# A change to a kernel

A Trainium2 kernel in Tile for eight cores. Each change is traced through the code before it is run; then its result is given, and at the end why.

## The inputs

From the reference program:

~~~python
D_MODEL = 1024
BATCH = 1
SEQ = 256
DEPTH = 2
GRID_W = 64
CTX_LEN = 256
RMS_EPS = 1e-6
N_MOD = 9
D_FF = 2816
POOL_WINDOWS = (2, 4, 8, 16)
POOL_GROUPS = len(POOL_WINDOWS)
POOL_DIM = D_MODEL // 2
POOL_GROUP_DIM = POOL_DIM // POOL_GROUPS
MLA_HEADS = D_MODEL // 128
QK_NOPE_DIM = 64
QK_ROPE_DIM = 32
QK_HEAD_DIM = QK_NOPE_DIM + QK_ROPE_DIM
V_HEAD_DIM = 64
Q_LORA_RANK = 768
KV_LORA_RANK = 256
ROPE_AXIS_DIM = QK_ROPE_DIM // 2
ROPE_THETA = 10000.0
ATTN_SCALE = 1.0 / math.sqrt(QK_HEAD_DIM)
QBLOCK = 128
AB_IN_DIM = POOL_DIM + Q_LORA_RANK + KV_LORA_RANK + QK_ROPE_DIM
AB_OUT_DIM = POOL_DIM + MLA_HEADS * V_HEAD_DIM
CONV_DIM = D_MODEL
CONV_WIDTH = 3
N_EVEN = (DEPTH + 1) // 2
N_ODD = DEPTH // 2
kernel_name = 'hybrid_pool_mla_shortconv_dit_block'
_drawn_inputs = setup_float32
def setup_float32(seed: int = 0) -> dict:
    key = jax.random.key(0)
    ks = jax.random.split(key, 24)
    def nrm(k, shape, scale):
        return jax.random.normal(k, shape, jnp.float32) * scale
    D, F = D_MODEL, D_FF
    return {
        'x': nrm(ks[0], (BATCH, SEQ, D), 1.0),
        'c': nrm(ks[1], (BATCH, D), 1.0),
        'ctx': nrm(ks[2], (BATCH, CTX_LEN, D), 1.0),
        'c_ctx': nrm(ks[3], (D,), 1.0),
        'norm_g': 1.0 + nrm(ks[4], (DEPTH, 3, D), 0.02),
        'w_mod': nrm(ks[5], (DEPTH, D, N_MOD * D), 0.5 * D ** -0.5),
        'b_mod': nrm(ks[6], (DEPTH, N_MOD * D), 0.02),
        'ffn_w_gate': nrm(ks[7], (DEPTH, 2, D, F), D ** -0.5),
        'ffn_w_up': nrm(ks[8], (DEPTH, 2, D, F), D ** -0.5),
        'ffn_w_down': nrm(ks[9], (DEPTH, 2, F, D), F ** -0.5),
        'ab_w_in': nrm(ks[10], (N_EVEN, D, AB_IN_DIM), D ** -0.5),
        'pool_w': nrm(ks[11], (N_EVEN, POOL_GROUPS, POOL_GROUP_DIM, POOL_GROUP_DIM), POOL_GROUP_DIM ** -0.5),
        'pool_scale': 1.0 + nrm(ks[12], (N_EVEN, POOL_DIM), 0.1),
        'q_norm_g': 1.0 + nrm(ks[13], (N_EVEN, Q_LORA_RANK), 0.02),
        'w_uq': nrm(ks[14], (N_EVEN, Q_LORA_RANK, MLA_HEADS * QK_HEAD_DIM), Q_LORA_RANK ** -0.5),
        'kv_norm_g': 1.0 + nrm(ks[15], (N_EVEN, KV_LORA_RANK), 0.02),
        'w_ukv': nrm(ks[16], (N_EVEN, KV_LORA_RANK, MLA_HEADS * (QK_NOPE_DIM + V_HEAD_DIM)), KV_LORA_RANK ** -0.5),
        'ab_w_out': nrm(ks[17], (N_EVEN, AB_OUT_DIM, D), AB_OUT_DIM ** -0.5),
        'conv_w_in': nrm(ks[18], (N_ODD, D, 3 * CONV_DIM), D ** -0.5),
        'conv_w': nrm(ks[19], (N_ODD, CONV_WIDTH, CONV_DIM), CONV_WIDTH ** -0.5),
        'conv_w_out': nrm(ks[20], (N_ODD, CONV_DIM, D), CONV_DIM ** -0.5),
        'final_norm_g': 1.0 + nrm(ks[21], (D,), 0.02),
    }
def setup_float32(seed=0):
    import zlib
    import numpy as np
    out = dict(_drawn_inputs(seed))
    spreads = {}
    factors = {'ctx': 4.654,
     'norm_g': 3.898,
     'q_norm_g': 8.0,
     'w_uq': 2.669,
     'kv_norm_g': 8.0,
     'final_norm_g': 2.765}
    for name, (base, spread) in spreads.items():
        noise = np.random.default_rng([zlib.crc32(name.encode()), seed]).standard_normal(out[name].shape)
        drawn = base * np.exp(spread * noise) if base else spread * noise
        out[name] = __import__('jax').numpy.asarray(drawn.astype(out[name].dtype))
    for name, factor in factors.items():
        out[name] = (out[name] * factor).astype(out[name].dtype)
    return out
def setup_inputs():
    return {k: jnp.asarray(v).astype(jnp.bfloat16) for k, v in setup_float32(0).items()}
~~~

## The kernel

This version passes the check below. Parts that the changes do not touch are left out, as marked.

~~~python
import math
import numpy as np
import ml_dtypes
from concourse import mybir
import concourse.bass as bass
BF = mybir.dt.bfloat16
FH = mybir.dt.float16
F32 = mybir.dt.float32
I32 = mybir.dt.int32
AF = mybir.ActivationFunctionType
ALU = mybir.AluOpType
AX = mybir.AxisListType
GROUPS = [list(range(8))]
ALL = ("core_a", "core_b", "hbm")
EPS = 1e-6
SCALE = 1.0 / math.sqrt(96.0)
FB = 2
W1, W2, WM = 16, 8, 12
T = 16
def input_shard_spec():
    return {
        "x": (None, ALL, None),
# ... lines 23 to 36 left out
def _perm():
    return np.array([32 * R + 16 * h + t for h in range(2) for R in range(8) for t in range(T)])
def _rope():
    tok = np.arange(256)
    f = np.power(np.float32(10000.0), -np.arange(0, 16, 2, dtype=np.float32) / np.float32(16))
    ar = (tok // 64)[:, None].astype(np.float32) * f
    ac = (tok % 64)[:, None].astype(np.float32) * f
    cos = np.concatenate([np.cos(ar), np.cos(ar), np.cos(ac), np.cos(ac)], 1)
    sin = np.concatenate([np.sin(ar), np.sin(ar), np.sin(ac), np.sin(ac)], 1)
    return cos.astype(np.float32), sin.astype(np.float32)
# ... lines 47 to 58 left out
    return np.repeat(out, 2, axis=0).reshape(8, 2, 128, 256).transpose(0, 2, 1, 3).astype(ml_dtypes.bfloat16)
def kernel(tc, ins, outs):
    E = mybir.EngineType
    with tc.manual_schedule(engines={E.PE, E.DVE, E.Activation, E.Pool, E.SP}):
        _body(tc, ins, outs)
def _body(tc, ins, outs):
    nc = tc.nc
    out = outs[0]
    P = 128
# ... lines 68 to 71 left out
    two = np.tile(np.eye(32), (2, 2))
    sel_d = nc.inline_tensor(np.concatenate([np.tile(np.eye(T), (8, 1)), np.concatenate([two, 0 * two], 0)], 1).astype(bf), name="c_sel")
# ... lines 74 to 76 left out
    tabs_d = nc.inline_tensor(np.ascontiguousarray(np.concatenate([qt, kt], 1)), name="c_tabs")
    hi = float(np.float32(EPS).astype(bf))
    with tc.sbuf_pool(name="sb", bufs=1) as sb, tc.psum_pool(name="ps", bufs=1) as pp:
        V, A, TE, G = nc.vector, nc.scalar, nc.tensor, nc.gpsimd
        def tile(shape, dt, name):
            return sb.tile(list(shape), dt, name=name)
        def rot(shape, dt, name, bufs=2):
            return sb.tile(list(shape), dt, name=name, tag=name, bufs=bufs)
        def ptile(shape, dt, tag):
            return pp.tile(list(shape), dt, name="ps_" + tag, tag=tag, bufs=2 if tag in "gu" else 1)
        def after(dma, ins_):
            tc.add_manual_dep(dma.ins, ins_.ins.name, mybir.DependencyInfo(mybir.DependencyClass.Sync, mybir.DependencyReason.DATA), reason="pace")
        shared = []
        def rtile(shape, dt, name):
            t = tile(shape, dt, name)
            shared.append(t)
            return t
        NMOD = (32, 64, 24, 24, 24, 24)
        r_mod = [rtile([P, 8, n], F32, f"r_mod{i}") for i, n in enumerate(NMOD)]
        NU, NR = 14, 14
        r_u = [rtile([P, 8, 8, T], FH, f"r_u{i}") for i in range(NU)]
        r_p = [[rtile([P, 512], FH, f"r_p{i}_{n}") for n in range(2)] for i in range(NR)]
        r_zq = [rtile([96, 8, P], FH, f"r_zq{h}") for h in range(2)]
        r_kv = [rtile([P, 8, 3, n * T], FH, f"r_kv{n}{i}") for i, n in ((0, 2), (1, 1), (2, 1))]
        r_ss = rtile([P, 8, 2], F32, "r_ss")
        r_fin = [rtile([P, 1024], BF, f"r_fin{h}") for h in range(2)]
        nsem = 6 + NU + 2 * NR + 2 + 3 + 1 + 2
        junk = tile([P, 256], BF, "junk")
        V.memset(junk[:, 0:1], 0.0)
        epsl = tile([2, 2 * P], BF, "epsl")
        V.memset(epsl[:, 0:P], EPS - hi)
        V.memset(epsl[0:1, 0:P], hi)
        V.memset(epsl[:, P:2 * P], 1.0)
# ... lines 110 to 117 left out
        A.dma_start(out=cc2[:, 1:2], in_=ins["c_ctx"][:].rearrange("(p o) -> p o", o=1))
# ... lines 119 to 122 left out
        def load_mod(w, l, k, c0, c1, step=1024):
            for c in range(c0, c1, step):
                nc.sync.dma_start(out=w[:, c:c + step], in_=ins["w_mod"][l, :, k * 3072 + c:k * 3072 + c + step])
        ident = tile([P, P], BF, "ident")
        A.activation(out=junk[:, 1:2], in_=junk[:, 0:1], func=AF.Silu)
        A.dma_start(out=ident[:], in_=ident_d[:, :])
        load_mod(wm0[0], 0, 0, 0, 2048)
# ... lines 130 to 134 left out
        A.activation(out=scf[:], in_=cc2[:], func=AF.Silu)
        sel = tile([P, 80], BF, "sel")
        def load_ffn(l, i, dd=512, pairs=""):
            wg = rot([P, 8, 352], BF, "wg", FB)
            wu = rot([P, 8, 352], BF, "wu", FB)
            wd = rot([P, 3, 1024], BF, "wd", FB)
            def gen():
                for w, src in ((wg, "ffn_w_gate"), (wu, "ffn_w_up")):
                    name = "gu"[w is wu]
                    cuts = [(q, 2) for q in range(0, 8, 2)] if name in pairs else [(q, 1) for q in range(8)]
                    if name == "u" and pairs == "U":
                        cuts = ((0, 2), (2, 2), (4, 1), (5, 1), (6, 1), (7, 1))
                    for q, kk in cuts:
                        yield nc.sync.dma_start(out=w[:, q:q + kk, :],
                                                in_=ins[src][l, i, q * P:(q + kk) * P, :].rearrange("(k p) f -> p k f", p=P))
                for c in range(0, 1024, dd):
                    for j in range(3):
                        m = P if j < 2 else 96
                        yield nc.sync.dma_start(out=wd[0:m, j, c:c + dd], in_=ins["ffn_w_down"][l, i, j * P:j * P + m, c:c + dd])
            return (wg, wu, wd), gen()
# ... lines 155 to 163 left out
        w_kv = tile([P, 8, 288], BF, "w_kv")
# ... lines 165 to 167 left out
        wukv = tile([P, 2, 128], BF, "wukv")
# ... lines 169 to 197 left out
        with tc.collective(replica_groups=GROUPS, shared_outs=[t[:] for t in shared], sems=nsem) as cc:
            sems = iter(cc.sems)
            def gather(dst, src, pattern, **sizes):
                s = next(sems)
                inc = cc.remote_dma_broadcast_einops(dst, src, remote_sem=s, repeat=pattern, sizes=sizes)
                cc.wait_inc(s, inc, acquire=[dst])
            def scatter(dst, src, pattern, **sizes):
                s = next(sems)
                inc = cc.remote_dma_broadcast_einops(dst, src, remote_sem=s, rearrange=pattern, sizes=sizes)
                cc.wait_inc(s, inc, acquire=[dst])
            iu, ip = iter(r_u), iter(r_p)
            FC = ((0, 128), (1, 128), (2, 96))
            t3 = lambda ap: ap.rearrange("p (r t) -> p r t", t=T)
            def bc8(ap, n=T):
                return ap.unsqueeze(2).to_broadcast([P, 8, n])
# ... lines 213 to 216 left out
            msend = [tile([P, n], F32, f"modsend{i}") for i, n in enumerate(NMOD)]
            def mod_mm(idx, w, at, cols, j0, j1, tag="u", defer=False):
                n = (j1 - j0) * cols
                pm = ptile([P, 2 * n], F32, tag)
                for j in range(j0, j1):
                    o = 2 * cols * (j - j0)
                    TE.matmul(pm[:, o:o + 2 * cols], w[:, j * P:(j + 1) * P], scv[:, 0:2 * cols], start=True, stop=True)
                f = lambda: V.tensor_reduce(out=msend[idx][:, at // 2:at // 2 + n], in_=pm[:].rearrange("p (n w) -> p n w", w=2), axis=AX.X, op=ALU.add)
                return f if defer else f()
            def mod_send(idx):
                gather(r_mod[idx][:], msend[idx][:], "R p f -> S p R f")
            def mod_sum(idx):
                md = tile([P, NMOD[idx]], F32, f"modsum{idx}")
                V.tensor_reduce(out=md[:], in_=r_mod[idx][:].rearrange("p r f -> p f r"), axis=AX.X, op=ALU.add)
                return md
            bT, last = {}, {}
            SH, GS, GT = {}, {}, {}
            def ss_coef(key, l, k, m):
                mb = tile([P, 16], F32, "mb" + "%d%d%s" % key)
                V.tensor_tensor(out=mb[:], in0=m, in1=bT[l][:, k * 24:k * 24 + 16], op=ALU.add)
                gs = tile([P, 8], F32, "gs" + "%d%d%s" % key)
                V.scalar_tensor_tensor(out=gs[:], in0=mb[:, 8:16], scalar=1.0, in1=ng(l, k), op0=ALU.add, op1=ALU.mult)
                GS[key], SH[key] = gs[:], mb[:, 0:8]
            def gate_coef(key, l, k, m, mul):
                g2 = tile([P, 8], F32, "gt" + "%d%d%s" % key)
                V.tensor_tensor(out=g2[:], in0=m, in1=bT[l][:, k * 24 + 16:k * 24 + 24], op=ALU.add)
                if mul != 1.0:
                    V.tensor_scalar(out=g2[:], in0=g2[:], scalar1=mul, scalar2=None, op0=ALU.mult)
                GT[key] = g2[:]
            def rsqrt(x, shape, fill=()):
                n = shape[1]
                fill = iter(fill)
# ... lines 249 to 260 left out
            def square(h):
                sq = rot([P, 8, T], BF, "sq", 4)
                V.tensor_tensor(out=sq[:], in0=h[:], in1=h[:], op=ALU.mult)
                return sq
            def mean_sq(sq):
                pms = ptile([P, T], F32, "st")
                TE.matmul(pms[:], epsl[:, 0:P], epsl[:, P:P + T], start=True, stop=False)
                for c in range(8):
                    TE.matmul(pms[:], ones[:], sq[:, c, :], start=False, stop=(c == 7))
                return pms
            def mean_sq2(sq):
                pms = ptile([P, 2 * T], F32, "st")
                TE.matmul(pms[:], epsl[:, 0:P], epsl[:, P:P + 2 * T], start=True, stop=False)
                for c in range(8):
                    TE.matmul(pms[:], ones[:], sq[:, c, :, :].rearrange("p a t -> p (a t)"), start=False, stop=(c == 7))
                return pms[:, 0:T], pms[:, T:2 * T]
            def stats(h):
                return mean_sq(square(h))
            def rs_b(rs):
                return rs[:].unsqueeze(1).to_broadcast([P, 8, T])
            def scaled(h, key):
                hg = rot([P, 8, T], F32, "hn", 4)
                V.tensor_tensor(out=hg[:], in0=h[:], in1=bc8(GS[key]), op=ALU.mult)
                return hg
            def norm_tail(*jobs, mid=None):
                last["own"] = []
                normed(*((hg[:], hg, pms) for hg, pms, key in jobs), mid=mid)
                out = []
                for hg, pms, key in jobs:
                    us = rot([P, 8, T], FH, "us", 4)
                    V.tensor_tensor(out=us[:], in0=hg[:], in1=bc8(SH[key]), op=ALU.add)
                    last["own"].append(us)
                    out.append(send_u(us))
                return out if len(jobs) > 1 else out[0]
            def norm_own(hg, pms, key):
                normed((hg[:], hg, pms))
                us = rot([P, 8, T], FH, "uo", 2)
                V.tensor_tensor(out=us[:], in0=hg[:], in1=bc8(SH[key]), op=ALU.add)
                return us
            def normed(*jobs, mid=None):
# ... lines 301 to 312 left out
                for i, (out, hg, pms) in enumerate(jobs):
                    V.scalar_tensor_tensor(out=out, in0=rs_b(q[i]), scalar=2.2825189, in1=hg[:], op0=ALU.add, op1=ALU.mult)
            def send_u(us):
                d = next(iu)
                gather(d[:].rearrange("p r c t -> p r (c t)"), us[:].rearrange("p c t -> p (c t)"), "R p f -> S p R f")
                return d
            def sum_up(d):
                y = ptile([P, 8, T], F32, "y")
                for c in range(8):
                    TE.matmul(y[:, c, :], d[c // 4][:, (c % 4) * P:(c % 4 + 1) * P], sel[:, 0:T], start=True, stop=True)
                return y
            def update(h, d, gkey):
                y = sum_up(d)
                tmp = rot([P, 8, T], F32, "tmp")
                V.tensor_tensor(out=tmp[:], in0=y[:], in1=bc8(GT[gkey]), op=ALU.mult)
                V.tensor_tensor(out=h[:], in0=h[:], in1=tmp[:], op=ALU.add)
            def down(pairs, n, tag="o"):
                po = ptile([P, 512], F32, "o%d" % n if tag == "o" else tag)
                for i, (a, b) in enumerate(pairs):
                    TE.matmul(po[:], a, b[:, n * 512:(n + 1) * 512], start=(i == 0), stop=(i == len(pairs) - 1))
                return po
            def push(po, n, d, eng):
                pt = rot([P, 512], FH, "part%d" % n)
                i = (A.copy if eng is A else V.tensor_copy)(out=pt[:], in_=po[:])
                scatter(d[n][:], pt[:], "R (S t) f -> S (R t) f", t=T)
                last["push"] = i
            class Half:
                def __init__(self, u, w, tag="y"):
                    self.tag = tag
                    self.u, (self.wg, self.wu, self.wd) = u, w
                    self.sg = rot([P, 3, P], F32, "sg")
                    self.hh = rot([P, 3, P], FH, "hh")
                def mm(self, ps, w, ch, m):
                    for k in range(8):
                        TE.matmul(t3(ps), w[:, k, ch * P:ch * P + m], self.u[:, :, k, :], start=(k == 0), stop=(k == 7))
                def g(self, a=0, b=3):
                    if a == 0:
                        self.pg = ptile([P, 3, P], F32, "g")
                    for ch, m in FC[a:b]:
                        self.mm(self.pg[0:m, ch, :], self.wg, ch, m)
                    if b == 3:
                        A.activation(out=self.sg[:, 0:2, :], in_=self.pg[:, 0:2, :], func=AF.Silu)
                        A.activation(out=self.sg[0:96, 2, :], in_=self.pg[0:96, 2, :], func=AF.Silu)
                def up(self):
                    self.up_mm(0)
                    self.up_mm(1)
                    self.up_hh()
                    self.up_mm(2)
                def up_mm(self, ch):
                    if ch == 0:
                        self.pu = ptile([P, 2, P], F32, "u")
                    if ch < 2:
                        self.mm(self.pu[:, ch, :], self.wu, ch, P)
                        return
                    pv = ptile([96, P], F32, self.tag)
                    self.mm(pv[:], self.wu, 2, 96)
                    V.scalar_tensor_tensor(out=self.hh[0:96, 2, :], in0=pv[:], scalar=1.0 / 16, in1=self.sg[0:96, 2, :],
                                           op0=ALU.mult, op1=ALU.mult)
                def up_hh(self):
                    V.scalar_tensor_tensor(out=self.hh[:, 0:2, :], in0=self.pu[:], scalar=1.0 / 16, in1=self.sg[:, 0:2, :],
                                           op0=ALU.mult, op1=ALU.mult)
                def down(self, d):
                    for n in range(2):
                        push(down([(self.hh[0:m, ch, :], self.wd[0:m, ch, :]) for ch, m in FC], n), n, d, A)
                def down_both(self, d):
                    po = [ptile([P, 512], F32, "o%d" % n) for n in range(2)]
                    for n, ch in ((0, 0), (0, 1), (1, 0), (0, 2), (1, 1), (1, 2)):
                        m = FC[ch][1]
                        TE.matmul(po[n][:], self.hh[0:m, ch, :], self.wd[0:m, ch, n * 512:(n + 1) * 512], start=(ch == 0), stop=(ch == 2))
                        if ch == 2:
                            push(po[n], n, d, A)
            def warm(n, tag="g", w=P):
                d = ptile([P, 512], F32, tag)
                for _ in range(n):
                    TE.matmul(d[:, 0:w], ones[:], warmer[:, 0:w], start=True, stop=True)
# ... lines 388 to 405 left out
            def mod0(j0, j1):
                for j in range(j0, j1):
                    TE.matmul(pm[:].rearrange("p a b c -> p (a b c)")[:, 4 * j:4 * j + 4], wm0[0][:, j * P:(j + 1) * P], scv[:, 0:4], start=True, stop=True)
            mod0(0, 8)
            st4 = ptile([P, 64], F32, "st")
# ... lines 411 to 430 left out
            def sum0(s, si):
                V.tensor_reduce(out=m0[s][:], in_=r_mod[0][:].rearrange("p r (f a) -> p a f r", a=2)[:, si], axis=AX.X, op=ALU.add)
# ... lines 433 to 450 left out
            H = {n: Half(u0[n], w_a0, "o1") for n, s in order}
# ... lines 452 to 463 left out
            wkr = tile([P, 8, 96], BF, "wkr")
            for b in range(2):
                o = 256 + 16 * b
                G.tensor_scalar(out=wkr[:, :, 16 * b:16 * b + 8], in0=w_kv[:, :, o + 8:o + 16], scalar1=-1.0, scalar2=None, op0=ALU.mult)
                G.tensor_copy(out=wkr[:, :, 16 * b + 8:16 * b + 16], in_=w_kv[:, :, o:o + 8])
                G.tensor_copy(out=wkr[:, :, 32 + 32 * b:64 + 32 * b], in_=w_kv[:, :, 256:288])
            H["gA"].up()
            H["gA"].down(rp["gA"])
            md1 = mod_sum(1)
            m1v = md1[:].rearrange("p (a b) -> p a b", b=2)
            def coefs1(s, si):
                gate_coef((0, 0, s), 0, 0, m1v[:, 0:8, si], 8.0)
                ss_coef((0, 1, s), 0, 1, m1v[:, 8:24, si])
            coefs1("h", 0)
            tabB = tile([P, 96], F32, "tabB")
            pt = ptile([P, 96], BF, "st")
            TE.transpose(pt[:], sB[:], ident[0:96, 0:96])
            V.tensor_copy(out=tabB[:], in_=pt[:])
            bT[1] = tabB[:, 0:72]
            kvg, gq = tabB[:, 80:82], tabB[0:96, 72:80]
            wq = tile([96, 8, P], FH, "wq")
            for k in range(8):
                A.activation(out=wq[:, k, 0:96], in_=wuq[:, k, :], func=AF.Copy, scale=gq[:, k:k + 1])
            for b in range(2):
                o = 64 + 16 * b
                G.tensor_scalar(out=wq[:, :, 96 + 16 * b:104 + 16 * b], in0=wq[:, :, o + 8:o + 16], scalar1=-1.0, scalar2=None, op0=ALU.mult)
                G.tensor_copy(out=wq[:, :, 104 + 16 * b:112 + 16 * b], in_=wq[:, :, o:o + 8])
            wk3 = tile([P, 3, P], FH, "wk3")
            G.memset(wk3[:], 0.0)
            G.tensor_copy(out=wk3[64:128, 2, 64:128], in_=identh[64:128, 64:128])
            wv = tile([P, 2, 64], FH, "wv")
            for k in range(2):
                A.activation(out=wk3[:, k, 0:64], in_=wukv[:, k, 0:64], func=AF.Copy, scale=kvg[:, k:k + 1])
                A.activation(out=wv[:, k, :], in_=wukv[:, k, 64:128], func=AF.Copy, scale=kvg[:, k:k + 1])
            sq2 = tile([P, 8, 2, T], BF, "sq2")
            hgs = []
            for i, n in enumerate(("hA", "hB")):
                update(hT[n], rp[n], (0, 0, "h"))
                V.tensor_tensor(out=sq2[:, :, i, :], in0=hT[n][:], in1=hT[n][:], op=ALU.mult)
                hgs.append(scaled(hT[n], (0, 1, "h")))
                H["gB"].g(i, i + 1)
            st2 = mean_sq2(sq2)
            H["gB"].g(2, 3)
            A.activation(out=junk[:, 1:2], in_=junk[:, 0:1], func=AF.Exp)
            uh = norm_tail((hgs[0], st2[0], (0, 1, "h")), (hgs[1], st2[1], (0, 1, "h")))
            uo = last["own"]
            H["gB"].up()
            coefs1("g", 1)
            update(hT["gA"], rp["gA"], (0, 0, "g"))
            sq = square(hT["gA"])
            hg = scaled(hT["gA"], (0, 1, "g"))
            H["gB"].down(rp["gB"])
            st = mean_sq(sq)
            kx = tile([P, 512], FH, "kx")
            vt = tile([P, 4, 64], FH, "vt")
            snd = []
            for n in (2, 1, 1):
                snd.append(tile([P, 3, n * T], FH, f"kvsend{len(snd)}"))
                G.memset(snd[-1][:], 0.0)
            class KV:
                def __init__(self, us, i):
                    self.us, self.i, self.n = us, i, len(us) * T
                def z(self, tag="g"):
                    n, own = self.n, self.i == 0
                    self.pz = ptile([P, 4, n], F32, tag)
                    a, b = ((0, 64), (32, 96))[not own]
                    rows = slice(0, 64) if own else slice(64, 128)
                    for j, u in enumerate(self.us):
                        at = slice(j * T, (j + 1) * T)
                        for c in range(2):
                            for k in range(8):
                                TE.matmul(self.pz[:, c, at], w_kv[:, k, c * P:(c + 1) * P], u[:, k, :], start=(k == 0), stop=(k == 7))
                        for k in range(8):
                            TE.matmul(self.pz[rows, 2, at], wkr[:, k, a:b], u[:, k, :], start=(k == 0), stop=(k == 7))
                    self.sq = tile([P, 2, n], BF, f"kvsq{self.i}")
                    A.activation(out=self.sq[:], in_=self.pz[:, 0:2, :], func=AF.Square)
                    self.hz = tile([P, 2, n], F32, f"kvhz{self.i}")
                    self.last = A.copy(out=self.hz[:], in_=self.pz[:, 0:2, :])
                    if own:
                        self.kt = tile([64, n], FH, "kvkt")
                        V.tensor_tensor(out=self.kt[:], in0=self.pz[0:64, 2, :], in1=ktab[:], op=ALU.mult)
                    else:
                        A.copy(out=snd[self.i][64:128, 2, :], in_=self.pz[64:128, 2, :])
                def ss(self, tag):
                    n = self.n
                    self.ps = ptile([P, n], F32, tag)
                    TE.matmul(self.ps[:], epsl[:, 0:P], epsl[:, P:P + n], start=True, stop=False)
                    for c in range(2):
                        TE.matmul(self.ps[:], ones4[:], self.sq[:, c, :], start=False, stop=(c == 1))
                    if self.i == 0:
                        TE.matmul(self.pz[64:128, 3, :], sel[0:64, 16:80], self.kt[:], start=True, stop=True)
                        A.copy(out=snd[0][64:128, 2, :], in_=self.pz[64:128, 3, :])
                def norm(self):
                    n = self.n
                    y, r, q = (tile([P, n], F32, f"kv{a}{self.i}") for a in "yrq")
                    yb = lambda t: t[:].unsqueeze(1).to_broadcast([P, 2, n])
                    V.tensor_scalar(out=y[:].bitcast(I32), in0=self.ps[:].bitcast(I32), scalar1=-0.5, scalar2=1594953728.0, op0=ALU.mult, op1=ALU.add)
                    V.tensor_tensor(out=r[:], in0=self.ps[:], in1=y[:], op=ALU.mult)
                    V.tensor_tensor(out=self.hz[:], in0=self.hz[:], in1=yb(y), op=ALU.mult)
                    V.tensor_tensor(out=r[:], in0=r[:], in1=y[:], op=ALU.mult)
                    V.scalar_tensor_tensor(out=q[:], in0=r[:], scalar=-2.2533052, in1=r[:], op0=ALU.add, op1=ALU.mult)
                    V.scalar_tensor_tensor(out=snd[self.i][:, 0:2, :], in0=yb(q), scalar=2.2825189, in1=self.hz[:], op0=ALU.add, op1=ALU.mult)
                    gather(r_kv[self.i][:].rearrange("p r c t -> p r (c t)"), snd[self.i][:].rearrange("p c t -> p (c t)"), "R p f -> S p R f")
                def keys(self, tag):
                    r, n, o = r_kv[self.i], self.n, (0, 256, 384)[self.i]
                    pk = ptile([P, 8, n], F32, tag)
                    for c in range(3):
                        TE.matmul(pk[:], wk3[:, c, :], r[:, :, c, :], start=(c == 0), stop=(c == 2))
                    A.copy(out=kx[:, o:o + 8 * n], in_=pk[:].rearrange("p r t -> p (r t)"))
                def gap(self):
                    n = self.n
                    self.zv = tile([P, 2, 8, n], FH, f"kvzv{self.i}")
                    A.copy(out=self.zv[:], in_=r_kv[self.i][:, :, 0:2, :].rearrange("p r c t -> p c r t"))
                def vals(self, tag):
                    n, o = self.n, (0, 256, 384)[self.i]
                    nb, z = 8 * n // P, self.zv[:].rearrange("p c r t -> p c (r t)")
                    pv = ptile([P, nb, 64], F32, tag)
                    for b in range(nb):
                        for c in range(2):
                            TE.matmul(pv[:, b, :], z[:, c, b * P:(b + 1) * P], wv[:, c, :], start=(c == 0), stop=(c == 1))
                    A.copy(out=vt[:, o // P:o // P + nb, :], in_=pv[:])
            zp = tile([P, 2, P], FH, "zp")
            zw = tile([P, 2, 64], FH, "zw")
            def zq(h):
                pz = ptile([96, P], F32, "o%d" % h)
                for k in range(8):
                    TE.matmul(t3(pz[:]), w_q[:, k, :], uh[h][:, :, k, :], start=(k == 0), stop=(k == 7))
                zs = rot([96, P], FH, "zqs")
                A.copy(out=zs[:], in_=pz[:])
                gather(r_zq[h][:], zs[:], "R p f -> S p R f")
                sq = rot([96, P], BF, "sqq")
                A.activation(out=sq[:], in_=pz[:], func=AF.Square)
                return sq
            sss = tile([P, 2], F32, "sss")
            def ssq(*sq):
                ps = ptile([P, 2], F32, "y")
                for h in range(2):
                    TE.matmul(ps[:, h:h + 1], sq[h][:], ones4[0:96, 0:1], start=True, stop=True)
                return ps
            def ssq_send(ps):
                i = V.tensor_copy(out=sss[:], in_=ps[:])
                gather(r_ss[:], sss[:], "R p f -> S p R f")
                return i
            def pool_z(h):
                pz = ptile([P, P], F32, "u")
                for k in range(8):
                    TE.matmul(t3(pz[:]), w_pl[:, k, :], uh[h][:, :, k, :], start=(k == 0), stop=(k == 7))
                A.copy(out=zp[:, h, :], in_=pz[:])
            def pool_w():
                pw = ptile([P, 2, 64], F32, "o1")
                for h in range(2):
                    TE.matmul(pw[:, h, :], zp[:, h, :], wpool[:], start=True, stop=True)
                A.copy(out=zw[:], in_=pw[:])
# ... lines 617 to 619 left out
            def load_l1(k, n=384):
                wm1[k] = rot([P, 3072], BF, "wm", 3)
                for c in range(0, 3072, n):
                    yield nc.sync.dma_start(out=wm1[k][:, c:c + n], in_=ins["w_mod"][1, :, k * 3072 + c:k * 3072 + c + n])
            def load_more():
                yield nc.sync.dma_start(out=wpool[:], in_=ins["pool_w"][0, 0])
                yield nc.sync.dma_start(out=band[:], in_=band_d[bass.ds(pid, 1), :, :, :].rearrange("o p h f -> (o p) h f"))
                yield nc.sync.dma_start(out=wo[0:64, :], in_=ins["ab_w_out"][0, bass.ds(pid * 64 + 512, 64), :])
                yield nc.sync.dma_start(out=wo[64:128, :], in_=ins["ab_w_out"][0, bass.ds(pid * 64, 64), :])
            def load_conv():
                for j in range(3):
                    n = 2 if j == 2 else 1
                    for k in range(0, 8, n):
                        yield nc.sync.dma_start(out=wci[:, k:k + n, j, :], in_=ins["conv_w_in"][0, k * P:(k + n) * P, bass.ds(pid * 128 + j * 1024, 128)]
                                                .rearrange("(k p) f -> p k f", p=P))
            def load_wco():
                for c in (0, 512):
                    yield nc.sync.dma_start(out=wco[:, c:c + 512], in_=ins["conv_w_out"][0, :, c:c + 512])
            def run(gen, n=99, gate=None):
                for i in range(n):
                    dma = next(gen, None)
                    if dma is None:
                        return
                    if gate is not None and i == 0:
                        after(dma, gate)
            KH = KV(uo, 0)
            KH.z()
            sqA = zq(0)
            sqB = zq(1)
            ug = [norm_own(hg, st, (0, 1, "g"))]
            gate_coef((0, 1, "h"), 0, 1, m1v[:, 24:32, 0], 1.0)
            KH.ss("y")
            KH.norm()
            ps = ssq(sqA, sqB)
            KG0 = KV(ug, 1)
            KG0.z()
            ssq_send(ps)
            pool_z(0)
            KG0.ss("o1")
            update(hT["gB"], rp["gB"], (0, 0, "g"))
            sq, hg = square(hT["gB"]), scaled(hT["gB"], (0, 1, "g"))
            KG0.norm()
            pool_z(1)
            stB = mean_sq(sq)
            ycat = tile([P, 256], FH, "ycat")
            qx = tile([P, 256], FH, "qx")
            def q_of(h):
                pq = ptile([P, P], F32, "u")
                for c in range(8):
                    TE.matmul(pq[:], wq[:, c, :], r_zq[h][:, c, :], start=(c == 0), stop=(c == 7))
                return lambda: V.tensor_tensor(out=qx[:, h * P:(h + 1) * P], in0=pq[:], in1=qtab[:, h * P:(h + 1) * P], op=ALU.mult)
            q0 = q_of(0)
            ug.append(norm_own(hg, stB, (0, 1, "g")))
            q0()
            q_of(1)()
            def rs_q():
                a = tile([P, 4, 2], F32, "ssum")
                G.tensor_tensor(out=a[:], in0=r_ss[:, 0:4, :], in1=r_ss[:, 4:8, :], op=ALU.add)
                G.tensor_tensor(out=a[:, 0:2, :], in0=a[:, 0:2, :], in1=a[:, 2:4, :], op=ALU.add)
                x = tile([P, 2], F32, "rsqx")
                G.tensor_tensor(out=x[:], in0=a[:, 0, :], in1=a[:, 1, :], op=ALU.add)
                G.tensor_scalar(out=x[:], in0=x[:], scalar1=1.0 / 3.0 / SCALE / SCALE, scalar2=EPS / SCALE / SCALE, op0=ALU.mult, op1=ALU.add)
                y = tile([P, 2], F32, "rsqy")
                G.tensor_scalar(out=y[:].bitcast(I32), in0=x[:].bitcast(I32), scalar1=-0.5, scalar2=1594953728.0, op0=ALU.mult, op1=ALU.add)
                r = tile([P, 2], F32, "rsqr")
                G.tensor_tensor(out=r[:], in0=x[:], in1=y[:], op=ALU.mult)
                G.tensor_tensor(out=r[:], in0=r[:], in1=y[:], op=ALU.mult)
                G.tensor_scalar(out=x[:], in0=r[:], scalar1=-2.2533052, scalar2=None, op0=ALU.add)
                G.tensor_tensor(out=r[:], in0=x[:], in1=r[:], op=ALU.mult)
                G.tensor_scalar(out=r[:], in0=r[:], scalar1=2.2825189, scalar2=None, op0=ALU.add)
                G.tensor_tensor(out=r[:], in0=r[:], in1=y[:], op=ALU.mult)
                return [r[:, 0:1], r[:, 1:2]]
            s_ps, pr, ri, prT, mx = {}, {}, {}, {}, {}
            def scores(h):
                s_ps[h] = ptile([P, 512], F32, "g")
                TE.matmul(s_ps[h][:], qx[:, h * P:(h + 1) * P], kx[:], start=True, stop=True)
            def smax(h):
                mx[h] = tile([P, 1], F32, f"mx{h}")
                V.reduce_max(out=mx[h][:], in_=s_ps[h][:], axis=AX.X)
            def soft(h):
                nmx = tile([P, 1], F32, f"nmx{h}")
                V.scalar_tensor_tensor(out=nmx[:], in0=mx[h][:], scalar=-1.0, in1=rsq[h], op0=ALU.mult, op1=ALU.mult)
                pr[h] = tile([P, 512], FH, f"pr{h}")
                sm = tile([P, 1], F32, f"sm{h}")
                A.activation(out=pr[h][:], in_=s_ps[h][:], func=AF.Exp, bias=nmx[:], scale=rsq[h], accum_out=sm[:])
                ri[h] = (sm, tile([P, 1], F32, f"ri{h}"))
            def prob(h):
                V.reciprocal(out=ri[h][1][:], in_=ri[h][0][:])
                V.tensor_scalar(out=pr[h][:], in0=pr[h][:], scalar1=ri[h][1][:], scalar2=None, op0=ALU.mult)
                pT = ptile([P, 4, P], FH, "u")
                for j in range(4):
                    TE.transpose(pT[:, j, :], pr[h][:, j * P:(j + 1) * P], identh[:])
                return pT
            def prob_ev(h, pT):
                prT[h] = tile([P, 4, P], FH, f"prT{h}")
                V.tensor_copy(out=prT[h][:], in_=pT[:])
            def pv(h):
                o_ps = ptile([64, P], F32, ("y", "st")[h])
                for j in range(4):
                    TE.matmul(o_ps[:], vt[:, j, :], prT[h][:, j, :], start=(j == 0), stop=(j == 3))
                A.copy(out=ycat[0:64, h * P:(h + 1) * P], in_=o_ps[:])
            def proj(h, eng):
                for n in range(2):
                    push(down([(ycat[:, h * P:(h + 1) * P], wo[:])], n, "og"[h]), n, d[h], eng[n])
            KH.keys("o0")
            KG1 = KV(ug[1:], 2)
            KG1.z()
            run(load_more(), gate=KG1.last)
            w_b0, g_b0 = load_ffn(0, 1, pairs="gu")
            run(g_b0)
            run(load_l1(0, 768))
            KG0.keys("o1")
            KH.gap()
            KG0.gap()
            KG1.ss("y")
            rsq = rs_q()
            KG1.norm()
            mod_mm(2, wm0[2], 0, 1, 0, 24, "st")
            mod_send(2)
            warm(12, "u")
            KH.vals("y")
            KG0.vals("st")
            KG1.keys("o1")
            scores(0)
            smax(0)
            scores(1)
            KG1.gap()
            soft(0)
            smax(1)
            soft(1)
            KG1.vals("y")
            warm(8, "o0")
            pT0 = prob(0)
            pool_w()
            pT1 = prob(1)
            py = ptile([64, 256], F32, "o0")
            for h in range(2):
                TE.matmul(py[:], zw[:, h, :], band[:, h, :], start=(h == 0), stop=(h == 1))
            A.activation(out=ycat[64:128, :], in_=py[:], func=AF.Copy, scale=tabB[0:64, 85:86])
            d = [next(ip), next(ip)]
            prob_ev(0, pT0)
# ... lines 761 to 767 left out
            proj(1, (A, V))
            warm(14, "o0")
            w_a1, g_a1 = load_ffn(1, 0, dd=256, pairs="g")
            run(g_a1, 4, gate=last["push"])
            run(load_l1(1))
            run(g_a1)
            run(load_conv())
            run(load_l1(2, 256))
            run(load_wco())
            w_b1, g_b1 = load_ffn(1, 1)
            A.activation(out=junk[:, 1:2], in_=junk[:, 0:1], func=AF.Silu)
            HN = ("hA", "hB")
            class Late:
                def __init__(self, d, gkey, key, n="hB"):
                    self.d, self.gkey, self.key, self.n = d, gkey, key, n
                def a(self):
                    update(hT[self.n], self.d, self.gkey)
                    self.sq, self.hg = square(hT[self.n]), scaled(hT[self.n], self.key)
                def b(self):
                    self.st = mean_sq(self.sq)
                def c(self, mid=None):
                    return norm_tail((self.hg, self.st, self.key), mid=mid)
# ... lines 790 to 801 left out
            def late_mod(k):
                def f():
                    mod_mm(3 + k, wm1[k], 0, 1, 0, 24)
                    mod_send(3 + k)
                    warm(6)
                return f
            def late_coefs(k):
                def f():
                    md = mod_sum(3 + k)
                    ss_coef((1, k, "h"), 1, k, md[:, 0:16])
                    gate_coef((1, k, "h"), 1, k, md[:, 16:24], 64.0 if k == 1 else 8.0)
                return f
            def ffn_stage(us, w, gkey, key, late, mid=None, end=None, first=True, L=Late):
                X = Half(us[0], w)
# ... lines 816 to 834 left out
                Y = Half(us[1], w)
                Y.g()
                LA = L(d[0], gkey, key, "hA")
# ... lines 838 to 893 left out
            yb = tile([P, 2, P], FH, "yb")
# ... lines 895 to 897 left out
                yc.append(ptile([P, P], F32, ("st", "y")[h]))
# ... lines 899 to 910 left out
            for n, ap in (("g", GT[(1, 2, "h")]), ("f", fg)):
                wide[n] = tile([P, 8, T], F32, "wide_" + n)
                G.tensor_copy(out=wide[n][:], in_=bc8(ap))
            def rows(tag, i, *aps):
                ps = ptile([P, len(aps), P], F32, tag)
                for j, ap in enumerate(aps):
                    TE.transpose(ps[:, j, :], ap.rearrange("p c t -> p (c t)"), identf[:])
                A.copy(out=rT[:, i:i + len(aps), :], in_=ps[:])
# ... lines 919 to 930 left out
            class Fin:
                def __init__(self, d, gkey, key, n="hB"):
                    self.d, self.n, self.h = d, n, HN.index(n)
                def a(self):
                    y = ptile([P, P], F32, "g")
                    for c in range(8):
                        TE.matmul(y[:], selw[:, 112 - T * c:240 - T * c], self.d[c // 4][:, (c % 4) * P:(c % 4 + 1) * P], start=(c == 0), stop=(c == 7))
                    t, self.hg = (tile([P, P], F32, f"{n}{self.h}") for n in ("ft", "fg"))
                    self.ss = tile([P, 1], F32, f"fss{self.h}")
                    V.tensor_tensor(out=t[:], in0=y[:], in1=rh["g"], op=ALU.mult)
                    V.tensor_tensor(out=t[:], in0=t[:], in1=rh[self.n], op=ALU.add)
                    V.scalar_tensor_tensor(out=self.hg[:], in0=t[:], scalar=1.0, in1=t[:], op0=ALU.mult, op1=ALU.mult, accum_out=self.ss[:])
                    V.tensor_tensor(out=self.hg[:], in0=t[:], in1=rh["f"], op=ALU.mult)
                def b(self):
                    self.st = ptile([P, 1], F32, "st")
                    TE.matmul(self.st[:], epsl[:, 0:P], epsl[:, P:P + 1], start=True, stop=False)
                    TE.matmul(self.st[:], selm[:].rearrange("p c t -> p (c t)"), self.ss[:], start=False, stop=True)
# ... lines 948 to 964 left out
~~~

## The check

Each version is built for the chip and then run in the instruction-level simulator with its race detector on. The run must end, and the outputs must be finite and agree with the reference within bounds. A version can fail by a data race, a semaphore race, a deadlock, NaN or inf, wrong values, a read of memory that it has not written, or a refusal by the build. The simulator fills memory that was never written with NaN and refuses most reads of bytes that still belong to an earlier tile. Tile gives a tile its slot at its first write; tiles of one tag take their slots in the order in which the code first writes them, while other ready work may be reordered; a deadlock over slots is found when the kernel is built. The race detector takes semaphore waits and drains, with what follows from them, as order. Queue order serves between TensorE's matmuls and transposes, except in the row-tile case below; on another engine it does not order a compute instruction's write after an earlier compute instruction's read, whatever the distance. It also counts as data races, when nothing orders them, two engines on one PSUM bank and 32-partition quadrant, reads included; two matmuls from different row tiles of one tiling mode into one bank and quadrant; and two Pool instructions in which different Q7 cores both read or both write the same 16 partitions, the cores being counted from each operand's start partition. A wait on an engine's compute instruction covers its earlier compute instructions. Most reads of SBUF or PSUM bytes last written under another tensor's name are refused, padding included.

## Change 1, to the kernel above

~~~diff
--- before.py
+++ after.py
@@ -97,10 +97,10 @@
         r_u = [rtile([P, 8, 8, T], FH, f"r_u{i}") for i in range(NU)]
         r_p = [[rtile([P, 512], FH, f"r_p{i}_{n}") for n in range(2)] for i in range(NR)]
         r_zq = [rtile([96, 8, P], FH, f"r_zq{h}") for h in range(2)]
-        r_kv = [rtile([P, 8, 3, n * T], FH, f"r_kv{n}{i}") for i, n in ((0, 2), (1, 1), (2, 1))]
+        r_kv = [rtile([P, 8, 3, n * T], FH, f"r_kv{n}{i}") for i, n in ((0, 2), (1, 2))]
         r_ss = rtile([P, 8, 2], F32, "r_ss")
         r_fin = [rtile([P, 1024], BF, f"r_fin{h}") for h in range(2)]
-        nsem = 6 + NU + 2 * NR + 2 + 3 + 1 + 2
+        nsem = 6 + NU + 2 * NR + 2 + 2 + 1 + 2
         junk = tile([P, 256], BF, "junk")
         V.memset(junk[:, 0:1], 0.0)
         epsl = tile([2, 2 * P], BF, "epsl")
@@ -492,9 +492,6 @@
             G.memset(wk3[:], 0.0)
             G.tensor_copy(out=wk3[64:128, 2, 64:128], in_=identh[64:128, 64:128])
             wv = tile([P, 2, 64], FH, "wv")
-            for k in range(2):
-                A.activation(out=wk3[:, k, 0:64], in_=wukv[:, k, 0:64], func=AF.Copy, scale=kvg[:, k:k + 1])
-                A.activation(out=wv[:, k, :], in_=wukv[:, k, 64:128], func=AF.Copy, scale=kvg[:, k:k + 1])
             sq2 = tile([P, 8, 2, T], BF, "sq2")
             hgs = []
             for i, n in enumerate(("hA", "hB")):
@@ -514,32 +511,36 @@
             hg = scaled(hT["gA"], (0, 1, "g"))
             H["gB"].down(rp["gB"])
             st = mean_sq(sq)
+            for k in range(2):
+                A.activation(out=wk3[:, k, 0:64], in_=wukv[:, k, 0:64], func=AF.Copy, scale=kvg[:, k:k + 1])
+                A.activation(out=wv[:, k, :], in_=wukv[:, k, 64:128], func=AF.Copy, scale=kvg[:, k:k + 1])
             kx = tile([P, 512], FH, "kx")
             vt = tile([P, 4, 64], FH, "vt")
             snd = []
-            for n in (2, 1, 1):
+            for n in (2, 2):
                 snd.append(tile([P, 3, n * T], FH, f"kvsend{len(snd)}"))
                 G.memset(snd[-1][:], 0.0)
             class KV:
-                def __init__(self, us, i):
-                    self.us, self.i, self.n = us, i, len(us) * T
-                def z(self, tag="g"):
-                    n, own = self.n, self.i == 0
-                    self.pz = ptile([P, 4, n], F32, tag)
+                def __init__(self, i):
+                    self.i, self.n = i, 2 * T
+                    self.pz = ptile([P, 4, 2 * T], F32, "g")
+                def z(self, j, u):
+                    own = self.i == 0
                     a, b = ((0, 64), (32, 96))[not own]
                     rows = slice(0, 64) if own else slice(64, 128)
-                    for j, u in enumerate(self.us):
-                        at = slice(j * T, (j + 1) * T)
-                        for c in range(2):
-                            for k in range(8):
-                                TE.matmul(self.pz[:, c, at], w_kv[:, k, c * P:(c + 1) * P], u[:, k, :], start=(k == 0), stop=(k == 7))
+                    at = slice(j * T, (j + 1) * T)
+                    for c in range(2):
                         for k in range(8):
-                            TE.matmul(self.pz[rows, 2, at], wkr[:, k, a:b], u[:, k, :], start=(k == 0), stop=(k == 7))
+                            TE.matmul(self.pz[:, c, at], w_kv[:, k, c * P:(c + 1) * P], u[:, k, :], start=(k == 0), stop=(k == 7))
+                    for k in range(8):
+                        TE.matmul(self.pz[rows, 2, at], wkr[:, k, a:b], u[:, k, :], start=(k == 0), stop=(k == 7))
+                def zev(self):
+                    n = self.n
                     self.sq = tile([P, 2, n], BF, f"kvsq{self.i}")
                     A.activation(out=self.sq[:], in_=self.pz[:, 0:2, :], func=AF.Square)
                     self.hz = tile([P, 2, n], F32, f"kvhz{self.i}")
                     self.last = A.copy(out=self.hz[:], in_=self.pz[:, 0:2, :])
-                    if own:
+                    if self.i == 0:
                         self.kt = tile([64, n], FH, "kvkt")
                         V.tensor_tensor(out=self.kt[:], in0=self.pz[0:64, 2, :], in1=ktab[:], op=ALU.mult)
                     else:
@@ -553,19 +554,24 @@
                     if self.i == 0:
                         TE.matmul(self.pz[64:128, 3, :], sel[0:64, 16:80], self.kt[:], start=True, stop=True)
                         A.copy(out=snd[0][64:128, 2, :], in_=self.pz[64:128, 3, :])
-                def norm(self):
+                def norm(self, fill=()):
                     n = self.n
+                    fill = iter(fill)
                     y, r, q = (tile([P, n], F32, f"kv{a}{self.i}") for a in "yrq")
                     yb = lambda t: t[:].unsqueeze(1).to_broadcast([P, 2, n])
-                    V.tensor_scalar(out=y[:].bitcast(I32), in0=self.ps[:].bitcast(I32), scalar1=-0.5, scalar2=1594953728.0, op0=ALU.mult, op1=ALU.add)
-                    V.tensor_tensor(out=r[:], in0=self.ps[:], in1=y[:], op=ALU.mult)
-                    V.tensor_tensor(out=self.hz[:], in0=self.hz[:], in1=yb(y), op=ALU.mult)
-                    V.tensor_tensor(out=r[:], in0=r[:], in1=y[:], op=ALU.mult)
-                    V.scalar_tensor_tensor(out=q[:], in0=r[:], scalar=-2.2533052, in1=r[:], op0=ALU.add, op1=ALU.mult)
-                    V.scalar_tensor_tensor(out=snd[self.i][:, 0:2, :], in0=yb(q), scalar=2.2825189, in1=self.hz[:], op0=ALU.add, op1=ALU.mult)
+                    for f in (lambda: V.tensor_scalar(out=y[:].bitcast(I32), in0=self.ps[:].bitcast(I32), scalar1=-0.5, scalar2=1594953728.0, op0=ALU.mult, op1=ALU.add),
+                              lambda: V.tensor_tensor(out=r[:], in0=self.ps[:], in1=y[:], op=ALU.mult),
+                              lambda: V.tensor_tensor(out=self.hz[:], in0=self.hz[:], in1=yb(y), op=ALU.mult),
+                              lambda: V.tensor_tensor(out=r[:], in0=r[:], in1=y[:], op=ALU.mult),
+                              lambda: V.scalar_tensor_tensor(out=q[:], in0=r[:], scalar=-2.2533052, in1=r[:], op0=ALU.add, op1=ALU.mult),
+                              lambda: V.scalar_tensor_tensor(out=snd[self.i][:, 0:2, :], in0=yb(q), scalar=2.2825189, in1=self.hz[:], op0=ALU.add, op1=ALU.mult)):
+                        f()
+                        for g in fill:
+                            g()
+                            break
                     gather(r_kv[self.i][:].rearrange("p r c t -> p r (c t)"), snd[self.i][:].rearrange("p c t -> p (c t)"), "R p f -> S p R f")
                 def keys(self, tag):
-                    r, n, o = r_kv[self.i], self.n, (0, 256, 384)[self.i]
+                    r, n, o = r_kv[self.i], self.n, 256 * self.i
                     pk = ptile([P, 8, n], F32, tag)
                     for c in range(3):
                         TE.matmul(pk[:], wk3[:, c, :], r[:, :, c, :], start=(c == 0), stop=(c == 2))
@@ -575,7 +581,7 @@
                     self.zv = tile([P, 2, 8, n], FH, f"kvzv{self.i}")
                     A.copy(out=self.zv[:], in_=r_kv[self.i][:, :, 0:2, :].rearrange("p r c t -> p c r t"))
                 def vals(self, tag):
-                    n, o = self.n, (0, 256, 384)[self.i]
+                    n, o = self.n, 256 * self.i
                     nb, z = 8 * n // P, self.zv[:].rearrange("p c r t -> p c (r t)")
                     pv = ptile([P, nb, 64], F32, tag)
                     for b in range(nb):
@@ -642,25 +648,27 @@
                         return
                     if gate is not None and i == 0:
                         after(dma, gate)
-            KH = KV(uo, 0)
-            KH.z()
             sqA = zq(0)
             sqB = zq(1)
             ug = [norm_own(hg, st, (0, 1, "g"))]
             gate_coef((0, 1, "h"), 0, 1, m1v[:, 24:32, 0], 1.0)
-            KH.ss("y")
-            KH.norm()
+            pool_z(0)
             ps = ssq(sqA, sqB)
-            KG0 = KV(ug, 1)
-            KG0.z()
-            ssq_send(ps)
-            pool_z(0)
-            KG0.ss("o1")
             update(hT["gB"], rp["gB"], (0, 0, "g"))
             sq, hg = square(hT["gB"]), scaled(hT["gB"], (0, 1, "g"))
-            KG0.norm()
-            pool_z(1)
+            ssq_send(ps)
+            KH = KV(0)
+            KH.z(0, uo[0])
             stB = mean_sq(sq)
+            KH.z(1, uo[1])
+            KG = KV(1)
+            ug.append(norm_own(hg, stB, (0, 1, "g")))
+            KH.zev()
+            KG.z(0, ug[0])
+            KH.ss("y")
+            KG.z(1, ug[1])
+            KG.zev()
+            KH.norm()
             ycat = tile([P, 256], FH, "ycat")
             qx = tile([P, 256], FH, "qx")
             def q_of(h):
@@ -668,27 +676,16 @@
                 for c in range(8):
                     TE.matmul(pq[:], wq[:, c, :], r_zq[h][:, c, :], start=(c == 0), stop=(c == 7))
                 return lambda: V.tensor_tensor(out=qx[:, h * P:(h + 1) * P], in0=pq[:], in1=qtab[:, h * P:(h + 1) * P], op=ALU.mult)
-            q0 = q_of(0)
-            ug.append(norm_own(hg, stB, (0, 1, "g")))
-            q0()
-            q_of(1)()
             def rs_q():
-                a = tile([P, 4, 2], F32, "ssum")
-                G.tensor_tensor(out=a[:], in0=r_ss[:, 0:4, :], in1=r_ss[:, 4:8, :], op=ALU.add)
-                G.tensor_tensor(out=a[:, 0:2, :], in0=a[:, 0:2, :], in1=a[:, 2:4, :], op=ALU.add)
-                x = tile([P, 2], F32, "rsqx")
-                G.tensor_tensor(out=x[:], in0=a[:, 0, :], in1=a[:, 1, :], op=ALU.add)
-                G.tensor_scalar(out=x[:], in0=x[:], scalar1=1.0 / 3.0 / SCALE / SCALE, scalar2=EPS / SCALE / SCALE, op0=ALU.mult, op1=ALU.add)
-                y = tile([P, 2], F32, "rsqy")
-                G.tensor_scalar(out=y[:].bitcast(I32), in0=x[:].bitcast(I32), scalar1=-0.5, scalar2=1594953728.0, op0=ALU.mult, op1=ALU.add)
-                r = tile([P, 2], F32, "rsqr")
-                G.tensor_tensor(out=r[:], in0=x[:], in1=y[:], op=ALU.mult)
-                G.tensor_tensor(out=r[:], in0=r[:], in1=y[:], op=ALU.mult)
-                G.tensor_scalar(out=x[:], in0=r[:], scalar1=-2.2533052, scalar2=None, op0=ALU.add)
-                G.tensor_tensor(out=r[:], in0=x[:], in1=r[:], op=ALU.mult)
-                G.tensor_scalar(out=r[:], in0=r[:], scalar1=2.2825189, scalar2=None, op0=ALU.add)
-                G.tensor_tensor(out=r[:], in0=r[:], in1=y[:], op=ALU.mult)
-                return [r[:, 0:1], r[:, 1:2]]
+                x, y, r, q, z = (tile([P, 2], F32, "rq_" + n) for n in "xyrqz")
+                return [z[:, 0:1], z[:, 1:2]], (
+                    lambda: V.tensor_reduce(out=x[:], in_=r_ss[:].rearrange("p r h -> p h r"), axis=AX.X, op=ALU.add),
+                    lambda: V.tensor_scalar(out=x[:], in0=x[:], scalar1=1.0 / 3.0 / SCALE / SCALE, scalar2=EPS / SCALE / SCALE, op0=ALU.mult, op1=ALU.add),
+                    lambda: V.tensor_scalar(out=y[:].bitcast(I32), in0=x[:].bitcast(I32), scalar1=-0.5, scalar2=1594953728.0, op0=ALU.mult, op1=ALU.add),
+                    lambda: V.tensor_tensor(out=r[:], in0=x[:], in1=y[:], op=ALU.mult),
+                    lambda: V.tensor_tensor(out=r[:], in0=r[:], in1=y[:], op=ALU.mult),
+                    lambda: V.scalar_tensor_tensor(out=q[:], in0=r[:], scalar=-2.2533052, in1=r[:], op0=ALU.add, op1=ALU.mult),
+                    lambda: V.scalar_tensor_tensor(out=z[:], in0=q[:], scalar=2.2825189, in1=y[:], op0=ALU.add, op1=ALU.mult))
             s_ps, pr, ri, prT, mx = {}, {}, {}, {}, {}
             def scores(h):
                 s_ps[h] = ptile([P, 512], F32, "g")
@@ -721,33 +718,34 @@
             def proj(h, eng):
                 for n in range(2):
                     push(down([(ycat[:, h * P:(h + 1) * P], wo[:])], n, "og"[h]), n, d[h], eng[n])
-            KH.keys("o0")
-            KG1 = KV(ug[1:], 2)
-            KG1.z()
-            run(load_more(), gate=KG1.last)
+            q0 = q_of(0)
+            KG.ss("st")
+            q1 = q_of(1)
+            rsq, steps = rs_q()
+            KG.norm(steps)
+            steps[-1]()
+            q0()
+            q1()
+            run(load_more(), gate=KG.last)
             w_b0, g_b0 = load_ffn(0, 1, pairs="gu")
             run(g_b0)
             run(load_l1(0, 768))
-            KG0.keys("o1")
-            KH.gap()
-            KG0.gap()
-            KG1.ss("y")
-            rsq = rs_q()
-            KG1.norm()
+            pool_z(1)
             mod_mm(2, wm0[2], 0, 1, 0, 24, "st")
             mod_send(2)
+            KH.keys("o1")
+            KH.gap()
+            KH.vals("y")
             warm(12, "u")
-            KH.vals("y")
-            KG0.vals("st")
-            KG1.keys("o1")
+            KG.keys("o0")
             scores(0)
             smax(0)
             scores(1)
-            KG1.gap()
+            KG.gap()
             soft(0)
             smax(1)
             soft(1)
-            KG1.vals("y")
+            KG.vals("y")
             warm(8, "o0")
             pT0 = prob(0)
             pool_w()
~~~

### Trace

1. The diff, hunk by hunk.
 - `r_kv`: three receive buffers become two of [128, 8, 3, 32]. `nsem` loses one.
 - The four weight activations into `wk3` and `wv` move to after `st = mean_sq(sq)`.
 - `snd` has two tiles. `KV` takes only an index, allocates `pz` (tag "g") in its constructor, and splits into `z(j, u)` and `zev()`.
 - `norm` takes a `fill` list. `keys` and `vals` use offset `256 * self.i`.
 - The middle sequence is reordered: `pool_z(0)` (tag "u"), `ssq` (tag "y"), `update(hT["gB"], ...)` (tag "y"), then `ssq_send(ps)`, then KH and KG.
 - `rs_q` moves from Pool to VectorE as seven closures with tiles `rq_x` to `rq_z`.
 - The tail has `q_of(0)`, `KG.ss("st")`, `q_of(1)`, `KG.norm(steps)`, `pool_z(1)`, `mod_mm` on "st", then keys, values and scores.

2. Semaphore count. Gathers on `r_kv` are now `KH.norm` and `KG.norm`, two calls, so the term 3 becoming 2 fits. Calls to `next(sems)` follow the code order, which is the same on every core. The count closes.

3. Shapes with n = 32. `pz` is [128, 4, 32] F32, 512 bytes per partition, inside one 2 KiB bank. `keys` fills [128, 8, 32] F32, 1 KiB, and copies 256 columns at 0 and at 256, covering all 512 columns of `kx`. `vals` has nb = 8*32/128 = 2 and writes `vt` blocks 0..1 and 2..3. For KG the two halves previously had separate key blocks (256 and 384). They now share one block, ordered by (rank, half, token), in keys and values alike, because `zv` flattens (r t) the same way. Softmax and the value sum do not depend on key order, so the values hold.

4. Does KG write every byte it sends? `G.memset(snd[-1][:], 0.0)` covers the tile. `A.copy(out=snd[1][64:128, 2, :])` writes the rotary rows from `pz[64:128, 2, :]`, both halves of which `z(0)` and `z(1)` write. `norm` writes planes 0 and 1. For KH, plane 2 takes its rows 64..127 from `pz[64:128, 3, :]`, written in `ss`. No unwritten byte is read.

5. Accumulation in `pz`. Each group of eight matmuls finishes before the next `start=True` in that bank. The Trainium skill's PSUM page says that flag clears bits and leaves data alone, so finished columns survive. `stB = mean_sq(sq)` comes between `KH.z(0)` and `KH.z(1)` but uses tag "st". Closed.

6. Weight activations. `wk3` is cleared by `G.memset`, and the moved `A.activation` calls write planes 0 and 1 before `KH.keys`. `wv` is written before `KH.vals`. `kvg` comes from `tabB`, written earlier. Nothing reads these two tiles between the old and new places.

7. The closures in `norm`. The six entries of the tuple run in order; after each, `for g in fill: g(); break` takes one step from the iterator. Six of the seven steps run: reduce, affine, seed, x*y, *y, q. Then `steps[-1]()` writes z = (q + 2.2825189)*y with q = (r - 2.2533052)*r. This matches the old chain. The reduce of `r_ss` over eight ranks replaces the Pool adds. `KH.norm()` has an empty fill, and `iter(())` yields nothing. All operands are in SBUF on VectorE and legal.

8. Tag "u", two slots. `pool_z(0)` is copied out by ScalarE before `q_of(0)` and `q_of(1)`. These take two slots and are read by `q0()` and `q1()`, both before `pool_z(1)` and `warm(12, "u")`. Tag "g": KH and KG hold both slots. KH's last reader is the `snd[0]` copy in `ss`, and KG's are in `zev`, all before `scores(0)`. Tag "st": `stB` is read by `norm_own` before `KG.ss("st")`, which `KG.norm` reads before `mod_mm(2, ..., "st")`. These three chains have the reader before the next writer.

9. Tag "y", one slot, since `bufs=2 if tag in "gu" else 1`. The new order is:
 `ps = ssq(sqA, sqB)`
 `update(hT["gB"], rp["gB"], (0, 0, "g"))`
 `sq, hg = square(hT["gB"]), scaled(...)`
 `ssq_send(ps)`.
 `ssq` does `ps = ptile([P, 2], F32, "y")` and two matmuls. It returns with `ps` unread. Its only reader is `i = V.tensor_copy(out=sss[:], in_=ps[:])` in `ssq_send`.
 `update` begins with `sum_up`, which does `y = ptile([P, 8, T], F32, "y")`. Its first matmul asks for the same single slot. Can it get the slot? Only after `ps` is released, which needs the `V.tensor_copy`.

10. Where does that copy stand on VectorE? `update` issues `V.tensor_tensor(out=tmp[:], in0=y[:], ...)`, then the add into `h`. `square` and `scaled` add two more VectorE instructions, and only then comes the copy. With VectorE in written order, `tmp` waits for the `sum_up` matmuls, the matmuls wait for release of `ps`, and the release waits for the copy behind `tmp`. The cycle is TensorE to VectorE to TensorE.

11. Could the copy be moved ahead? The kernel opens `tc.manual_schedule(engines={E.PE, E.DVE, E.Activation, E.Pool, E.SP})`, naming all five engines, which reads as keeping each queue in written order. If ready work were still lifted on VectorE, the copy, which depends only on `ssq`, could pass the blocked `tmp` and break the cycle. The Trainium skill's PSUM page makes VectorE's own queue strict FIFO, so nothing at run time can overtake. Removed with the old order was `ssq_send(ps)` placed before `update`; that line kept the slot free.

12. Remaining "y" users. `KH.ss("y")` comes after `ssq_send` and after `update`, and its reader `KH.norm` precedes `KH.vals("y")`. No second cycle. Tag "o1": `zq(1)` is copied and squared before `KH.keys("o1")`, and `KG.keys("o0")` follows `zq(0)` likewise.

13. Weighing. Values, shapes, semaphores and initialised bytes close. The one open fault is the single "y" slot: `sum_up` in `update` claims it before the VectorE copy that frees it, with VectorE blocked in front of that copy. In written order this is met on every schedule, and a slot cycle is found at build time. The remaining chance is that the ready copy is moved ahead of the blocked work. The forecast is a deadlock over the PSUM slot.

Verdict before the run: it deadlocks (chance of passing: 17 in 100).

### Result

The version deadlocked.

~~~text
concourse.bass_interp.DeadlockException: Deadlock detected!
Tile ps_y_938 (needed by I-939, InstMatmult from kernel.py::322) is waiting for a slot of tag 'y' of pool 'ps' (bufs=1); all of that tag's slots are held by ps_y_935.
If the tiles on a line above must be live at the same time, raise bufs= for their tag or give some of them another tag.
Core 0, ins I-940, InstMatmult from kernel.py::322 deadlocked waiting for instruction I-939, InstMatmult from kernel.py::322 to start in instruction I-940
Core 0, ins I-941, InstMatmult from kernel.py::322 deadlocked waiting for instruction I-939, InstMatmult from kernel.py::322 to start in instruction I-941
Core 0, ins I-943, InstMatmult from kernel.py::322 deadlocked waiting for instruction I-939, InstMatmult from kernels/tile_own_9
~~~

## Trying a fix

Steps 9 and 10 found it: `ps_y_935` is the `ps` of `ssq`, and `ps_y_938` is the `y` of `sum_up`, whose first matmul is I-939. The repair tried puts the VectorE copy in `ssq_send(ps)` before `update`, without another slot.

~~~diff
--- before.py
+++ after.py
@@ -655,7 +655,7 @@
             pool_z(0)
             ps = ssq(sqA, sqB)
+            ssq_send(ps)
             update(hT["gB"], rp["gB"], (0, 0, "g"))
             sq, hg = square(hT["gB"]), scaled(hT["gB"], (0, 1, "g"))
-            ssq_send(ps)
             KH = KV(0)
             KH.z(0, uo[0])
~~~

The copy into `sss` now waits only for the two matmuls of `ssq`, so the slot is free before `sum_up` claims it. Semaphores keep one order on all cores, and no tile is added. The later users of "y", "st", "g", "u", "o0" and "o1" each have their reader queued before the next claim of their slot. The remaining risk is a fault in the merged KV path that the deadlock hid, or one in left-out lines. Chance of passing: 87 in 100.

The patched version passed the check.

The run confirms the deadlock is gone and shows none of the hidden faults the forecast feared; the patched version was not run on a chip. The patch cures the fault: `ssq_send(ps)` stands before `update` again, as before the change, with no added wait or slot. It gives up only issuing `update`, `square` and `scaled` ahead of that copy. The regrouped KV code stays, and the printed lines show no second place to mend.

## Why change 1 failed

With queues kept in written order, no access to a tile of a one-slot tag may wait, through data or through its engine's queue, for an instruction that depends on the tag's next tile. The change queued the copy of `ps` behind such an instruction. The single slot comes from `bufs=2 if tag in "gu" else 1`. That the slot comes free only after the last access to its tile is how Tile releases tiles. Before the change, `ssq_send(ps)` stood before `update` and kept these lines safe.

On a chip. The build stops while the instructions are being ordered, so no program exists and nothing reaches a chip.

The trace in hindsight. The forecast before the first run was right, and steps 9 and 10 decided it. Step 7's last sentence is too wide: the seven steps of `rs_q` have all operands in SBUF, but two of the six closures of `norm` read `self.ps`, which is in PSUM, as they did before the change.

Step 11 left open whether the copy might be moved ahead of the blocked VectorE work. The result settles that it was not. Step 8's claim that `norm_own` reads `stB` passes through `normed`, part of which is left out.

The patched version keeps all the other regrouped code and passes, so the semaphore count, the merged key blocks, the moved activations, the VectorE chain and the other PSUM tags traced in steps 2 to 8 and 12 caused no failure in the check.

To carry over. When a change moves an access to a tile of a one-slot tag, or a claim of that tag, list the tag's tiles in written order. For each, check that no access to it stands behind an instruction on its engine that depends on the tag's next tile, and that none waits for data that does.
